# A change to a kernel

A Trainium2 kernel in raw Bass. Each change is traced through the code before it is run; then its result is given, and at the end why.

## The inputs

From the reference program:

~~~python
D_MODEL = 1024
BATCH = 1
SEQ = 512
DEPTH = 2
DEC_BATCH = 1
DEC_SEQ = 32
PAST_LEN = 512
CHUNK = 64
N_MIXERS = 2
N_GLA = (DEPTH + 1) // 2
N_DIFF = DEPTH // 2
GLA_HEADS = 4
GLA_DK = D_MODEL // 2 // GLA_HEADS
GLA_DV = D_MODEL // GLA_HEADS
GLA_RANK = 16
GLA_TAU = 16.0
GLA_IN = 2 * GLA_HEADS * GLA_DK + 2 * GLA_HEADS * GLA_DV + GLA_RANK
DIFF_HEADS = D_MODEL // 128
DIFF_HD = 64
DIFF_DV = 2 * DIFF_HD
DIFF_IN = DIFF_HEADS * (4 * DIFF_HD + DIFF_DV)
Q_BLOCK = 128
D_FF = 2816
CONV_W = 3
EPS = 1e-6
kernel_name = 'hybrid_gla_diffattn_convffn_stream_step'
~~~

The reference program's inputs, by name, type and shape:

~~~text
x_prompt: float32 [1, 512, 1024]
x_sample: float32 [1, 32, 1024]
state_gla: float32 [1, 1, 4, 128, 256]
cache_diff_k: float32 [1, 1, 512, 8, 2, 64]
cache_diff_v: float32 [1, 1, 512, 8, 128]
state_ffn_conv: float32 [2, 1, 2, 5632]
c_prompt: float32 [1, 1024]
c_sample: float32 [1, 1024]
norm_mix: float32 [2, 1024]
norm_ffn: float32 [2, 1024]
w_ada: float32 [2, 1024, 6144]
b_ada: float32 [2, 6144]
gla_w_in: float32 [1, 1024, 3088]
gla_w_alpha: float32 [1, 16, 512]
gla_b_alpha: float32 [1, 512]
gla_norm: float32 [1, 256]
gla_w_out: float32 [1, 1024, 1024]
diff_w_in: float32 [1, 1024, 3072]
diff_q_norm: float32 [1, 64]
diff_k_norm: float32 [1, 64]
diff_lambda: float32 [1, 4, 64]
diff_norm: float32 [1, 128]
diff_w_out: float32 [1, 1024, 1024]
ffn_w_in: float32 [2, 1024, 5632]
ffn_conv_w: float32 [2, 3, 5632]
ffn_conv_b: float32 [2, 5632]
ffn_w_out: float32 [2, 2816, 1024]
~~~

## The kernel

This version passes the check below. Parts that the changes do not touch are left out, as marked.

~~~python
import math
from contextlib import ExitStack
import concourse.bass as bass
from concourse import mybir
F32 = mybir.dt.float32
F32R = mybir.dt.float32r
BF16 = mybir.dt.bfloat16
U32 = mybir.dt.uint32
ALU = mybir.AluOpType
ACT = mybir.ActivationFunctionType
AX_X = mybir.AxisListType.X
P = 128
# ... lines 13 to 15 left out
BC = 256
D = 1024
KT = D // P
# ... lines 19 to 43 left out
FFN_ORDER = [("up", 0), ("up", 1), ("down", 0), ("up", 2), ("down", 1), ("up", 3), ("down", 2), ("down", 3)]
NADA = 6 * D // BC
LNEXP = "natural_log_exp_and_others"
ADA_ORDER = [(0, b) for b in range(8)] + [(0, b) for b in range(8, NADA)] + [(1, b) for b in range(NADA)]
GLA_RIDERS, FFN_RIDERS, LAST_RIDERS = list(range(8, 20)), list(range(20, 44)), list(range(44, 48))
# ... lines 49 to 51 left out
DC = D + 1
# ... lines 53 to 57 left out
for _name, _k in [("c", 2 * KT), ("norm_g", 4 * KT), ("b_ada", DEPTH * 6 * KT), ("gla_g", 2), ("d_gain", 1), ("q_gain", 1), ("k_gain", 1),
                  ("conv", 6 * DEPTH * 2 * FT)]:
    VEC[_name] = (_n, _k)
# ... lines 61 to 65 left out
for _name, _k in [("ident", P), ("sel", 2), ("cmask", P), ("bones", P), ("selm", 2 * TS), ("fold", TS), ("smask", TS), ("isc0", 1), ("isc1", 1)]:
    CST[_name] = (_n, _k)
# ... lines 68 to 70 left out
def ffn_blocks(l):
    out = []
    for kind, c in FFN_ORDER:
        out += [(kind, l, c, b) for b in range(CH[c] if kind == "up" else D // BC)]
    return out
def stream_blocks():
    out = [("qk", 0), ("v", 0), ("qk", 1), ("v", 1), ("r", 0), ("qk", 2), ("v", 2), ("r", 1), ("qk", 3), ("v", 3), ("r", 2), ("r", 3)]
    out += [("gout", b) for b in range(4)] + ffn_blocks(0)
    for p in range(NPAIR):
        out += [("dk", p), ("dq", p), ("dv", p)]
    return out + [("doutA", b) for b in range(4)] + [("doutB", 0)] + ffn_blocks(1)
BL = stream_blocks()
BN = {name: n for n, name in enumerate(BL)}
NB = len(BL)
ROW_KINDS = ("v", "dv")
ROW_BLOCKS = [n for n, name in enumerate(BL) if name[0] in ROW_KINDS]
RAW_FREED = {i: BN[("dk", 0)] if BL[n] == ("dv", 0) else ROW_BLOCKS[i - 1] for i, n in enumerate(ROW_BLOCKS) if i}
# ... lines 88 to 96 stand in the diff
PAIR_BANKS = [0, 1, 2, 3, 7, 6, 0, 1]
block_kt = lambda n: CH[BL[n][2]] if BL[n][0] == "down" else KA if BL[n][0] == "doutA" else KT
UNITS = []
for _b, _name in enumerate(BL):
    if _name[0] in ROW_KINDS:
# ... lines 102 to 110 stand in the diff
def unit_at(name, t, half):
    return BU[BN[name]][2 * t + half]
def place_units():
    bank, prev = [], []
    last, counts, small = {}, {True: 0, False: 0}, 0
    for u, (n, t, half) in enumerate(UNITS):
        kind = BL[n][0]
        if BL[n] in PAIRED:
            at = u - FIRST_U[BN[next(a for a, z in PAIRS if BL[n] in (a, z))]]
            b = at % 4 if kind in ("gout", "down") else PAIR_BANKS[at]
        elif kind == "up" and BL[n][2:] == (0, 2):
            b = (4, 5, 7, 6)[u - FIRST_U[n]]
        elif BL[n] in KMAJOR:
            b = u - FIRST_U[n]
# ... lines 125 to 130 stand in the diff
        prev.append(last.get(b))
        last[b] = u
    evac_no = [0] * len(UNITS)
    for n, name in enumerate(BL):
        if name[0] == "up" and name in PAIRED:
# ... lines 136 to 142 stand in the diff
        for u in us:
            on_act = BL[UNITS[u][0]][0] in ACT_KINDS
            counts[on_act] += 1
            evac_no[u] = counts[on_act]
# ... lines 147 to 159 stand in the diff
            low_prev.append(low_prev[n - 1])
        else:
            if n in ON_THIRD:
                hi.append((2, 0))
# ... lines 164 to 168 left out
            low.append((ring, 0))
            low_prev.append(low_last.get(ring))
            ring = (ring + 1) % 3
        hi_last[hi[n][0]] = n
        low_last[low[n][0]] = n
# ... lines 174 to 187 stand in the diff
    n = first + sum(len(pieces[w]) for w in pieces if w < which)
    return n + 1 + next(i for i, p in enumerate(pieces[which]) if p in ((m, half), (m, None)))
sq_at = lambda which, m, half: piece_count(KT, NORM_PIECES, which, m, half)
acc_at = lambda which, m, half: piece_count(KT // 2, ACC_PIECES, which, m, half)
sums_at = lambda which, half: 2 * which + half
# ... lines 193 to 198 stand in the diff
    return 6 + i % 2, 0, 6 + i % 2, BC
RIDER_AT = [rider_place(i) for i in range(NPRO)]
GLA_FILL = [
# ... lines 202 to 218 left out
DOUT_B = list(range(FIRST_U[BN[("doutB", 0)]], LAST_U[BN[("doutB", 0)]] + 1))
TAIL_A = 4
def diff_fill(p):
    us = block_units(("dv", p))[2:]
    if p + 1 < NPAIR:
        us = us + block_units(("dk", p + 1)) + block_units(("dq", p + 1)) + block_units(("dv", p + 1))[:2]
        steps = DIFF_STEPS
    else:
        us = us + DOUT_A[:-TAIL_A]
# ... lines 228 to 230 left out
class Steps:
    def __init__(self, eng, sem):
        self.eng, self.sem, self.n = eng, sem, 0
    def then(self, ins):
        self.n += 1
        ins.then_inc(self.sem, 1)
        self.eng.wait_ge(self.sem, self.n)
def hybrid_stream_step(nc, A, O):
    ctx = ExitStack()
    with ctx:
        def sb(name, shape, dt=F32, c=ctx):
            return c.enter_context(nc.sbuf_tensor(name, shape, dt))
        def sem(name):
            return ctx.enter_context(nc.semaphore(name))
# ... lines 245 to 345 left out
        pr = a_raw[:, :, 0:D].rearrange("p s (c n) -> p s c n", c=2)
# ... lines 347 to 349 left out
        def low_cols(t, n, c0, c1):
            slot, at = LOW_AT[n]
# ... lines 352 to 356 left out
        c_gla = [a_part[:, :, :].rearrange("p a b -> p (a b)"), sq_flat[:, 0:D]]
        prod_gla = oT[:, KT - 2:KT, :].rearrange("p k t -> p (k t)")[:, 0:D]
# ... lines 359 to 363 left out
        first_half, second_half = slice(0, KT * BC // 2), slice(KT * BC // 2, KT * BC)
        score_bank = lambda gu: 2 + 2 * (gu % 2)
        vec_in, cst_in, conv_in, masks_in = sem("vec_in"), sem("cst_in"), sem("conv_in"), sem("masks_in")
        first_in, first_hi_ok, first_low_ok, next_hi_ok = sem("first_in"), sem("first_hi_ok"), sem("first_low_ok"), sem("next_hi_ok")
        x_in = [sem("x_in%d" % i) for i in range(4)]
        pro_in = [sem("pro_in%d" % i) for i in range(8)]
        w_in = [sem("w_in%d" % i) for i in range(4)]
        v_raw_in = sem("v_raw_in")
        a_in = [sem("a_in%d" % i) for i in range(2)]
        crow_in, crow_one, crow_ok, arow_ok, bias_ok = (sem(x) for x in ("crow_in", "crow_one", "crow_ok", "arow_ok", "bias_ok"))
        aw_in, gla_in, lam_loaded = sem("aw_in"), sem("gla_in"), sem("lam_loaded")
        s_in = [sem("s_in%d" % i) for i in range(2)]
        kc_in = [sem("kc_in%d" % i) for i in range(2)]
        out_done = sem("out_done")
        s_stored = [sem("s_stored%d" % i) for i in range(2)]
        k_stored = [sem("k_stored%d" % i) for i in range(2)]
        v_stored = [sem("v_stored%d" % i) for i in range(2)]
        nc_stored = sem("nc_stored")
        w_hi_ok, w_lo_ok = sem("w_hi_ok"), sem("w_lo_ok")
        unit_done, evac_a, evac_d = sem("unit_done"), sem("evac_a"), sem("evac_d")
        const_ok, smp_ok, warm_ok = sem("const_ok"), sem("smp_ok"), sem("warm_ok")
        c_zero, c_ok = sem("c_zero"), sem("c_ok")
        ada_mm_ok, ada_part_ok, ada_sel_ok, ada_ok = sem("ada_mm_ok"), sem("ada_part_ok"), sem("ada_sel_ok"), sem("ada_ok")
        sq_ok, acc_ok, sums_ok, rstd_ok = sem("sq_ok"), sem("acc_ok"), sem("sums_ok"), sem("rstd_ok")
        xs_ok, h_hi_ok, h_ok = sem("xs_ok"), sem("h_hi_ok"), sem("h_ok")
        dve_step, act_step = sem("dve_step"), sem("act_step")
        aw_hi_ok, aw_ok, alow_ok, al_one, alT_ok, att_zero = (sem(x) for x in ("aw_hi_ok", "aw_ok", "alow_ok", "al_one", "alT_ok", "att_zero"))
        logit_ok, lsp_ok, logit_out, b_ok, exp_ok, qkd_ok = (sem(x) for x in (
            "logit_ok", "lsp_ok", "logit_out", "b_ok", "exp_ok", "qkd_ok"))
        kd_turned, kd_out, att_ok, att_out = (sem(x) for x in ("kd_turned", "kd_out", "att_ok", "att_out"))
        u_ok, s_ok, o_ok, o_out, o_root, on_ok, on_turned, gated = (sem(x) for x in (
            "u_ok", "s_ok", "o_ok", "o_out", "o_root", "on_ok", "on_turned", "gated"))
        up_ok, conv_ok, silu_ok, prod_ok, act_hi_ok, act_ok = (sem(x) for x in (
            "up_ok", "conv_ok", "silu_ok", "prod_ok", "act_hi_ok", "act_ok"))
        lam_ok, lam_exp, lam_done = sem("lam_ok"), sem("lam_exp"), sem("lam_done")
        hsum_ok, hlog_ok, hinv_ok, heads_ok = (sem(x) for x in ("hsum_ok", "hlog_ok", "hinv_ok", "heads_ok"))
        sc_ok, mx_ok, p_ok, a_ok, a_turned, a_out, av_ok, av_out = (sem(x) for x in (
            "sc_ok", "mx_ok", "p_ok", "a_ok", "a_turned", "a_out", "av_ok", "av_out"))
        ort_ok, od_ok, od_turned, od_hi_ok, od_out = (sem(x) for x in ("ort_ok", "od_ok", "od_turned", "od_hi_ok", "od_out"))
# ... lines 403 to 405 left out
        def _(sp):
            def load(n):
                if n >= NB:
                    return
                if LOW_PREV[n] is not None:
                    sp.wait_ge(unit_done, LAST_U[LOW_PREV[n]] + 1)
                m = block_kt(n) * BC
                sp.dma_start(low_cols(w_raw, n, 0, m), A["wst"][n, :, 0:m]).then_inc(w_in[loaded_at(n)[0]], 16)
# ... lines 414 to 441 left out
            sp.dma_start(w_raw[:, 0, second_half], A["wst"][0, :, second_half]).then_inc(w_in[0], 16)
# ... lines 443 to 454 left out
            for n in range(3, NB):
                load(n)
                raw_load(n)
                done = BL[n - 3]
# ... lines 459 to 463 left out
                if done == ("gout", 0):
# ... lines 465 to 467 left out
                if done == ("down", 0, 2, 0) or done == ("down", 1, 2, 0):
# ... lines 469 to 471 left out
                if done == ("down", 0, 3, 3):
# ... lines 473 to 475 left out
            for m in range(KT):
                sp.wait_ge(evac_d, U_EVAC[FIRST_U[BN[("down", 1, 3, m // 2)]] + 2 * (m % 2) + 1])
# ... lines 478 to 485 left out
        def _(pool):
            pool.memset(ones[:, :], 1.0).then_inc(const_ok, 1)
            pool.memset(eps[:, :], EPS).then_inc(const_ok, 1)
            def row_load(n):
                for t in range(2):
                    if n:
                        pool.wait_ge(arow_ok, 4 * (n - 1) + 2 * (t + 1))
                    if n < len(GLA_RIDERS):
                        pool.dma_start(a_raw[:, t, 0:D], A["ada_g"][n, t]).then_inc(a_in[t], 16)
# ... lines 495 to 514 left out
            def values_out(p):
                pool.wait_ge(evac_d, U_EVAC[LAST_U[BN[("dv", p)]]])
# ... lines 517 to 537 left out
            pool.dma_start(c_row[:, :, 0:D], A["c_row"].partition_broadcast(P)).then_inc(crow_in, 16)
            pool.memset(c_row[:, :, D:DC], 1.0).then_inc(crow_one, 1)
# ... lines 540 to 542 left out
            pool.wait_ge(unit_done, LAST_U[BN[("down", 0, 3, 3)]] + 1)
# ... lines 544 to 556 left out
            pool.dma_start(c_row[:, :, 0:D], A["c_row"].partition_broadcast(P)).then_inc(crow_in, 16)
            pool.memset(c_row[:, :, D:DC], 1.0).then_inc(crow_one, 1)
# ... lines 559 to 561 left out
        def _(pe):
# ... lines 563 to 567 left out
            def unit_terms(u, k):
                n, t, half = UNITS[u]
                kind = BL[n][0]
# ... lines 571 to 579 left out
                if kind == "down":
                    s = slice(0, HALF) if half == 0 else slice(HALF, W)
                    x_hi, x_lo = act_hi[:, BL[n][2] % 2, k, s], act_lo[:, BL[n][2] % 2, k, s]
                elif kind == "doutA":
# ... lines 584 to 589 left out
            def bank_free(u):
                if U_PREV[u] is not None:
                    pe.wait_ge(*freed(U_PREV[u]))
            def sample_rows(u):
                n = UNITS[u][0]
                x = h_smp if BL[n][0] == "v" else h_smp2
                pe.wait_ge(smp_ok, 1 if BL[n][0] == "v" else 2)
                pe.wait_ge(v_raw_in, 16 * (ROW_BLOCKS.index(n) + 1))
# ... lines 598 to 602 left out
            def unit(u):
                n = UNITS[u][0]
                if u == FIRST_U[n]:
                    pe.wait_ge(w_lo_ok, n + 1)
                bank_free(u)
                if BL[n][0] in ROW_KINDS and UNITS[u][1] == NPR:
                    sample_rows(u)
                    return
                kt = block_kt(n) if BL[n][0] != "doutB" else KT - KA
# ... lines 612 to 619 left out
            def units(us):
                for u in us:
                    unit(u)
            def first_block(name, stage, ks=range(KT)):
                n = BN[name]
# ... lines 625 to 631 left out
                elif n == 0 and ks[0] == KT // 2:
# ... lines 633 to 668 left out
            def first_pair(which, name):
                us = pair_units(name)
                stage = (0, 2, 3, 4)[which]
                for half in range(2):
                    if half == 0:
                        pe.wait_ge(w_lo_ok, BN[name] + 1)
# ... lines 675 to 684 left out
                    if half == 0:
                        units(us[2:4])
                    elif which == 2:
# ... lines 688 to 690 left out
                    else:
                        units(us[6:8])
            def first_tile(k, turned=None, piece=None):
# ... lines 694 to 700 left out
                elif k == KT // 2:
# ... lines 702 to 705 left out
                if turned is not None:
# ... lines 707 to 713 left out
                elif k == KT // 2:
# ... lines 715 to 718 left out
                if piece is not None:
# ... lines 720 to 777 left out
            def state_terms(h, pair):
                s = h % 2
                if pair == 0:
                    pe.wait_ge(kd_out, h + 1)
                    pe.wait_ge(*freed(LAST_U[BN[("v", h)]]))
# ... lines 783 to 814 left out
            def gla_slot(h):
                s = h % 2
                todo = iter(fill_units(h))
                def fill(step):
                    units([next(todo) for _ in range(GLA_STEPS[h][step])])
# ... lines 820 to 855 left out
            units(v0[1:])
# ... lines 857 to 859 left out
            first_block(("gout", 0), 1, range(0, 4))
            turn_outputs(GH - 1, (4, 5, 6))
            first_block(("gout", 0), 1, range(4, 8))
            units(block_units(("gout", 1)))
            us = pair_units(("gout", 2))
            units(us[0:5])
            stats(1, 0)
            units(us[5:8])
            def ffn(l):
                for kind, c in FFN_ORDER:
                    if kind == "down":
                        pe.wait_ge(act_ok, l * FT + C0[c] + CH[c])
                    for b in range(CH[c] if kind == "up" else D // BC):
# ... lines 873 to 884 stand in the diff
                if p >= NPAIR:
                    return
                n, which, piece = 6 * p + idx, idx // 3, idx % 3
                src = (sq, sqq)[which]
                us = block_units((("dk", "dq")[which], p))
# ... lines 890 to 904 left out
            def turn_heads(p, part, bank):
# ... lines 906 to 908 left out
                elif bank == 7:
# ... lines 910 to 916 left out
            def scores(gu):
# ... lines 918 to 925 left out
                pe.wait_ge(heads_ok, 6 * p + 3 + (3 if j is None else j + 1))
                if j is None:
# ... lines 928 to 944 left out
            def turn_weights(gu):
# ... lines 946 to 954 left out
                if j is None:
# ... lines 956 to 965 left out
            def values(gu):
                p, i = divmod(gu, NU)
                j, r = UNIT_ORDER[i]
                s = p % 2
                b6 = value_bank(gu)
                pe.wait_ge(a_out, gu + 1)
                if b6 == 7:
                    pe.wait_ge(av_out, gu)
                    pe.wait_ge(hlog_ok, min(6 * p + (11 if i == NU - 3 else 12), 6 * NPAIR))
                    if p:
                        pe.wait_ge(od_out, 3 * p)
                if j in (None, 0):
                    pe.wait_ge(*freed(block_units(("dv", p))[r]))
                if j is None:
                    for b in range(NPAST + 1):
                        for jj in range(2):
                            e = slice(jj * EV, (jj + 1) * EV)
                            v = vc[:, s, b, e] if b < NPAST else vd[:, s, NPR, e]
                            ins = mm(ps[jj * TS:(jj + 1) * TS, 6, 0:EV], aT[:, gu % 2, b * 2 * TS + jj * TS:b * 2 * TS + (jj + 1) * TS], v,
                                     start=(b == 0), stop=(b == NPAST), skip_group_check=True)
                    for jj in range(2):
                        ins = mm(ps[jj * TS:(jj + 1) * TS, 6, EV:2 * EV], fold, vd[:, s, NPR, jj * EV:(jj + 1) * EV], start=True, stop=True,
                                 skip_group_check=True)
                else:
                    for b in range(r + 1):
                        ins = mm(ps[:, b6, 0:EV], aT[:, gu % 2, b * P:(b + 1) * P], vd[:, s, b, j * EV:(j + 1) * EV], start=(b == 0), stop=(b == r))
                ins.then_inc(av_ok, 1)
            first_pair(2, ("dk", 0))
# ... lines 994 to 1003 left out
            for p in range(NPAIR):
                last = p == NPAIR - 1
                todo = diff_fill(p)
                for i in range(NU):
# ... lines 1008 to 1016 left out
                    units(todo[i][-1:])
# ... lines 1018 to 1021 left out
                    values(gu)
            units(DOUT_A[-TAIL_A:-TAIL_A + 2])
# ... lines 1024 to 1026 left out
            units(DOUT_A[-TAIL_A + 2:])
            units(DOUT_B[0:KT + 3])
            stats(3, 0)
            units(DOUT_B[KT + 3:])
            ffn(1)
        @block.scalar
        def _(act):
            step = Steps(act, act_step)
            A_ = act.activation
            def split(n, part=None):
                if n >= NB:
                    return
                if HI_PREV[n] is not None:
                    act.wait_ge(unit_done, LAST_U[HI_PREV[n]] + 1)
                slot, count = loaded_at(n)
                act.wait_ge(w_in[slot], count)
                m = block_kt(n) * BC
                c0, c1 = (0, m) if part is None else (part * m // 2, (part + 1) * m // 2)
                ins = act.copy(hi_cols(n, c0, c1), low_cols(w_raw, n, c0, c1))
                if part != 0:
                    ins.then_inc(w_hi_ok, 1)
            def square(which, m, half=None):
                c = PIECE_COLS[half]
                if which:
                    act.wait_ge(evac_d, U_EVAC[square_unit(which, m, 1 if half is None else half)])
                    if m >= 2:
                        act.wait_ge(acc_ok, acc_at(which, max(1, m - 2), half))
                    else:
                        act.wait_ge(h_ok, (0, H_BASE[2], H_BASE[3], H_BASE[4])[which])
                else:
                    act.wait_ge(x_in[m // 2], 16)
                A_(sq[:, m % 2, c] if which else x_squares[m], xT[:, m, c], ACT.Square).then_inc(sq_ok, 1)
# ... lines 1059 to 1065 stand in the diff
                act.wait_ge(sums_ok, which + 1)
                hv = acc[:, :].rearrange("p (a t) -> p a t", a=2)
                step.then(A_(hv, ps[:, 4:6, 0:HALF], ACT.Ln, bias=eps[:, :], scale=1.0 / D))
                A_(acc[:, :], acc[:, :], ACT.Exp, scale=-0.5).then_inc(rstd_ok, 1)
            def half_root(which, half):
                act.wait_ge(sums_ok, sums_at(which, half))
                c = PIECE_COLS[half]
                step.then(A_(acc[:, c], ps[:, 4 + half, 0:HALF], ACT.Ln, bias=eps[:, :], scale=1.0 / D))
                A_(acc[:, c], acc[:, c], ACT.Exp, scale=-0.5).then_inc(rstd_ok, 1)
            def half_modulated(which, half, ks):
                l, sub = which // 2, which % 2
                for k in ks:
                    act.wait_ge(xs_ok, XS_BASE[which] + KT * half + k + 1)
                    for grp, c in ((0, slice(0, HALF)),) if half == 0 else ((0, slice(HALF, TP)), (1, slice(TP, T))):
                        ins = A_(h_hi[:, k, c], sq[:, k % 2, c], ACT.Identity, bias=ada[:, l, 3 * sub * KT + k, grp:grp + 1])
                    ins.then_inc(h_hi_ok, 1)
# ... lines 1082 to 1095 left out
            def evacuate(u, then_split=True):
                n, t, half = UNITS[u]
                kind = BL[n][0]
                if kind not in ACT_KINDS:
                    if u == LAST_U[n] and then_split:
                        split(n + 2)
# ... lines 1102 to 1105 left out
                if kind == "qk":
                    A_(qk[:, BL[n][1] % 2, t, s], ps[:, b, 0:HALF], ACT.Identity, scale=DK ** -0.5 if t == 0 else 1.0).then_inc(evac_a, 1)
                elif kind == "r":
                    if t == 0 and half == 0 and BL[n][1] >= 2:
                        act.wait_ge(gated, BL[n][1] - 1)
                    A_(rT[:, BL[n][1] % 2, t, s], ps[:, b, 0:HALF], ACT.Silu).then_inc(evac_a, 1)
                elif kind in ("dk", "dq"):
                    p = BL[n][1]
                    squares, dst, gain_ = (sq, kT, k_gain) if kind == "dk" else (sqq, qT, st[:, 0:1])
                    if t == 0 and half == 0 and p:
                        act.wait_ge(heads_ok, 6 * p - (3 if kind == "dk" else 0))
                        if p >= 2:
                            act.wait_ge(sc_ok, NU * (p - 1))
                            if kind == "dk":
# ... lines 1120 to 1122 left out
                if u == LAST_U[n] and then_split:
                    split(n + 2)
# ... lines 1125 to 1131 left out
            ready_root()
            for k in range(KT):
                square(0, k)
# ... lines 1135 to 1148 left out
            act.wait_ge(w_in[0], 16)
# ... lines 1150 to 1156 left out
            act.wait_ge(w_in[1], 16)
# ... lines 1158 to 1189 left out
            def gla_slot(h):
# ... lines 1191 to 1209 left out
                if last:
                    act.wait_ge(gated, GH - 1)
                    act.wait_ge(unit_done, LAST_U[BN[("r", GH - 1)]] + 1)
# ... lines 1213 to 1239 left out
            split(2)
# ... lines 1241 to 1248 left out
            output_hi(oT, 4)
            output_hi(oT, 5)
            split(BN[("gout", 1)])
# ... lines 1252 to 1302 stand in the diff
                act.copy(up[:, t, 2:2 + HALF], ps[:, U_BANK[u], 0:HALF]).then_inc(evac_a, 1)
            def ffn(l):
                tile = l * 2 * FT
                gates_done = l * FT
                ub = 0
                act.wait_ge(conv_in, 16)
                act.wait_ge(crow_in, 48 + 16 * l)
                A_(c_row[:, :, 0:D], c_row[:, :, 0:D], ACT.Silu).then_inc(crow_ok, 1)
# ... lines 1311 to 1317 stand in the diff
                        continue
                    if c >= 2:
                        act.wait_ge(unit_done, LAST_U[BN[("down", l, c - 2, 3)]] + 1)
                    for b in range(CH[c]):
                        n = BN[(kind, l, c, b)]
                        j = b % 2
                        for t in range(2):
# ... lines 1325 to 1327 left out
                            if BL[n] not in PAIR_OF:
                                head_in(u0, t, l, tile)
                            elif t == 0:
# ... lines 1331 to 1343 left out
                            if t == (0 if BL[n] in PAIR_OF else 1):
                                split(n + 2)
# ... lines 1346 to 1365 left out
            def exps(gu):
# ... lines 1367 to 1374 left out
                if j is None:
# ... lines 1376 to 1384 left out
            def values_out(gu):
# ... lines 1386 to 1393 left out
                if j is None:
# ... lines 1395 to 1421 left out
            us, dv0 = pair_units(("dk", 0)), block_units(("dv", 0))
# ... lines 1423 to 1434 left out
            for p in range(NPAIR):
                last = p == NPAIR - 1
                todo = diff_fill(p)
                for i in range(NU):
# ... lines 1439 to 1447 left out
                    for u in todo[i][-1:]:
                        evacuate(u, last and i < NU - 1)
                        if not last and u == LAST_U[UNITS[u][0]]:
                            owed = UNITS[u][0] + 2
                    if last and i == NU - 2:
                        split(BN[("doutB", 0)])
# ... lines 1454 to 1458 left out
                    if owed is not None:
                        split(owed)
# ... lines 1461 to 1464 left out
            split(BN[("up", 1, 0, 0)])
            for m in range(KT):
                square(3, m, 0)
            for m in range(3):
                square(3, m, 1)
            half_root(3, 0)
            half_modulated(3, 0, (0,))
            square(3, 3, 1)
            half_modulated(3, 0, (1,))
            square(3, 4, 1)
            square(3, 5, 1)
            half_modulated(3, 0, (2,))
            square(3, 6, 1)
            square(3, 7, 1)
            half_modulated(3, 0, (3,))
            split(BN[("up", 1, 0, 1)], 0)
            half_modulated(3, 0, (4, 5))
            split(BN[("up", 1, 0, 1)], 1)
            half_modulated(3, 0, range(6, KT))
            half_root(3, 1)
            half_modulated(3, 1, range(KT))
            ffn(1)
        @block.vector
        def _(dve):
            step = Steps(dve, dve_step)
            TT, STT = dve.tensor_tensor, dve.scalar_tensor_tensor
            def low(n, part=None):
                if n >= NB:
                    return
                m = block_kt(n) * BC
                dve.wait_ge(w_hi_ok, n + 1)
                if n:
                    dve.wait_ge(w_lo_ok, n)
                c0, c1 = (0, m) if part is None else (part * m // 2, (part + 1) * m // 2)
                ins = TT(low_cols(w_lo, n, c0, c1), low_cols(w_raw, n, c0, c1), f32(hi_cols(n, c0, c1)), ALU.subtract)
                if part != 0:
                    ins.then_inc(w_lo_ok, 1)
# ... lines 1502 to 1508 left out
            def ada_rows(end=GLA_ROWS_DONE):
# ... lines 1510 to 1525 left out
                x = a_raw[:, t, 0:D] if gla else a_raw[:, t, :]
# ... lines 1527 to 1534 left out
            def make_gain(which, ks, n_ada):
                l, sub = which // 2, which % 2
                dve.wait_ge(ada_ok, min(n_ada, NPRO))
                if which:
                    dve.wait_ge(arow_ok, FFN_ROWS_DONE if which >= 2 else GLA_ROWS_DONE)
                if which == 1:
                    dve.wait_ge(bias_ok, 1)
                k0, k1 = ks
                first = (3 * sub + 1) * KT
                step.then(STT(out=gain[:, k0:k1, :], in0=ada[:, l, first + k0:first + k1, :], scalar=1.0,
                              in1=norm_g[:, 2 * sub + l, k0:k1, None].broadcast_to([P, k1 - k0, 2]), op0=ALU.add, op1=ALU.mult))
# ... lines 1546 to 1564 left out
            def half_tiles(which, half, ks):
                l, sub = which // 2, which % 2
                for k in ks:
                    if k == 0:
                        dve.wait_ge(rstd_ok, sums_at(which, half))
                        half_scaled(which, half, 0)
                    if k + 1 < KT:
                        half_scaled(which, half, k + 1)
                    dve.wait_ge(h_hi_ok, NORM_H[which] + KT * half + k + 1)
                    for grp, c in ((0, slice(0, HALF)),) if half == 0 else ((0, slice(HALF, TP)), (1, slice(TP, T))):
# ... lines 1575 to 1615 stand in the diff
            def evacuate(u, then_low=True):
                n, t, half = UNITS[u]
                kind = BL[n][0]
                if kind == "doutA":
                    b = BL[n][1]
                    stream_unit(u, 2 * b + t, half, 6 + 2, 0, unit_at(("down", 0, 3, b), t, half))
                if kind in ("v", "dv"):
                    dve.wait_ge(unit_done, u + 1)
                    dst = v_r if kind == "v" else vd
                    if kind == "dv" and t == 0 and BL[n][1] >= 2:
                        p = BL[n][1]
                        dve.wait_ge(v_stored[p % 2], 48 * (p // 2))
                        dve.wait_ge(av_ok, NU * (p - 1))
                    if kind == "v" and t == 0 and BL[n][1] >= 2:
                        dve.wait_ge(o_ok, NR * (BL[n][1] - 1))
                    dve.tensor_copy(dst[:, BL[n][1] % 2, t, :], ps[:, U_BANK[u], 0:BC]).then_inc(evac_d, 1)
                if u == LAST_U[n] and then_low:
                    low(n + 2)
# ... lines 1634 to 1636 left out
            def stream_unit(u, m, half, gate_row, junk_cols, u_before):
                l = gate_row // 6
                if u_before is not None:
                    dve.wait_ge(evac_d, U_EVAC[u_before])
                dve.wait_ge(unit_done, u + 1)
                src = ps[:, U_BANK[u], :]
                pieces = [(0, 0, HALF, 0)] if half == 0 else [(0, HALF, TP, 0), (1, TP, T, PB + junk_cols)]
                for grp, c0, c1, at in pieces:
                    ins = STT(out=xT[:, m, c0:c1], in0=src[:, at:at + c1 - c0], scalar=ada[:, l, (gate_row % 6) * KT + m, grp:grp + 1],
                              in1=xT[:, m, c0:c1], op0=ALU.mult, op1=ALU.add)
                ins.then_inc(evac_d, 1)
            def stream_out(name, gate_row, junk_cols, before, rows=False):
                for u in block_units(name):
                    n, t, half = UNITS[u]
                    m = 2 * name[-1] + t
                    u_before = None
                    if before == ("doutB",):
                        u_before = DOUT_B[KT * half + m]
                    elif before is not None:
                        u_before = unit_at(before + (name[-1],), t, half)
# ... lines 1657 to 1666 stand in the diff
            dve.memset(c_st[:, :, :], 0.0).then_inc(c_zero, 1)
            dve.wait_ge(vec_in, 16)
            for i in range(4):
                dve.wait_ge(sq_ok, 2 * i + 2)
                TT(x_squares[2 * i], x_squares[2 * i], x_squares[2 * i + 1], ALU.add).then_inc(acc_ok, 1)
            rms = (acc[:, 0:TP], acc[:, TP:T])
            def gain_of(i):
                ada_add(i)
                make_gain(0, (i, i + 1), i + 1)
# ... lines 1676 to 1718 left out
            def decayed(h):
# ... lines 1720 to 1723 left out
                dve.wait_ge(evac_a, U_EVAC[LAST_U[BN[("qk", h)]]])
# ... lines 1725 to 1765 left out
            def gated_out(h, banks):
                dve.wait_ge(on_turned, h + 1)
                dve.wait_ge(evac_a, U_EVAC[LAST_U[BN[("r", h)]]])
# ... lines 1769 to 1815 left out
            low(2)
# ... lines 1817 to 1824 left out
            low(BN[("gout", 1)], 0)
            output_lo(oT, 1, 6)
            output_lo(oT, 1, 7)
# ... lines 1828 to 1834 stand in the diff
                gates_done = l * FT
                ub = 0
                def rows(k):
# ... lines 1838 to 1840 left out
                for t in range(2):
                    dve.memset(up[:, t, 0:2], 0.0).then_inc(conv_ok, 1)
                for kind, c in FFN_ORDER:
# ... lines 1844 to 1853 stand in the diff
                        n = BN[(kind, l, c, b)]
                        j = b % 2
                        for t in range(2):
# ... lines 1857 to 1863 left out
                            if t == (0 if BL[n] in PAIR_OF else 1):
                                low(n + 2)
# ... lines 1866 to 1899 left out
            def maxima(gu):
# ... lines 1901 to 1908 left out
                if j is None:
# ... lines 1910 to 1916 left out
            def combined(gu):
# ... lines 1918 to 1923 left out
                if j is None:
# ... lines 1925 to 1936 left out
            def weights_out(gu):
# ... lines 1938 to 1942 left out
                if j is None:
# ... lines 1944 to 1962 left out
            us, dv0 = pair_units(("dk", 0)), block_units(("dv", 0))
# ... lines 1964 to 1977 left out
            for p in range(NPAIR):
                last = p == NPAIR - 1
                todo = diff_fill(p)
                for i in range(NU):
# ... lines 1982 to 1989 left out
                    for u in todo[i][:-1]:
                        evacuate(u, False)
                        owed = UNITS[u][0] + 2 if u == LAST_U[UNITS[u][0]] else owed
# ... lines 1993 to 1998 left out
                    if last and i == NU - 1:
                        low(BN[("doutB", 0)])
                    elif owed is not None:
                        low(owed)
                        owed = None
                    for u in todo[i][-1:]:
                        evacuate(u, False)
                        owed = UNITS[u][0] + 2 if u == LAST_U[UNITS[u][0]] else owed
# ... lines 2007 to 2016 left out
            low(BN[("up", 1, 0, 0)])
            evacuate(DOUT_A[-TAIL_A + 3], False)
            def last_out(us):
                for u in us:
                    n, m, half = UNITS[u]
                    stream_unit(u, m, half, 6 + 2, 0, DOUT_A[2 * m + half])
            last_out(DOUT_B[0:KT])
            make_gain(3, (0, KT), 44)
            last_out(DOUT_B[KT:KT + 4])
            half_tiles(3, 0, (0,))
            last_out(DOUT_B[KT + 4:KT + 6])
            half_tiles(3, 0, (1,))
            last_out(DOUT_B[KT + 6:])
            half_tiles(3, 0, range(2, KT))
            low(BN[("up", 1, 0, 1)])
            half_tiles(3, 1, range(KT))
            ffn(1)
def _layout(inputs):
# ... lines 2035 to 2044 left out
    for n, name in enumerate(BL):
# ... lines 2046 to 2048 left out
        elif kind == "v":
            w = gw[:, 2 * NQ + i * DV:2 * NQ + (i + 1) * DV]
        elif kind == "r":
            w = gw[:, 2 * NQ + NV + i * DV:2 * NQ + NV + (i + 1) * DV]
        elif kind == "gout":
            w = go[:, i * BC:(i + 1) * BC]
        elif kind == "doutA":
            w = do[0:KA * P, i * BC:(i + 1) * BC]
        elif kind == "doutB":
            w = np.concatenate([do[(KA + k) * P:(KA + k + 1) * P, b * BC:(b + 1) * BC] for k in range(KT - KA) for b in range(4)], axis=0)
        elif kind in ("dq", "dk", "dv"):
            c0 = ("dq", "dk", "dv").index(kind) * D + i * BC
            w = dw[:, c0:c0 + BC]
        elif kind == "up":
# ... lines 2063 to 2073 left out
    A["ada_p"] = np.ascontiguousarray(f("w_ada")[0, :, 0:2 * D].reshape(KT, P, 2, KT, P).transpose(3, 1, 0, 2, 4).reshape(NPRO, P, KT * BC))
    A["c_row"] = np.concatenate([f("c_prompt"), f("c_sample")], axis=0)
    rows = np.zeros((len(FFN_RIDERS + LAST_RIDERS), 2, P, DC), np.float32)
    for n, i in enumerate(FFN_RIDERS + LAST_RIDERS):
        l, b = ADA_ORDER[i]
        for t in range(2):
            e = slice(b * BC + t * P, b * BC + (t + 1) * P)
            rows[n, t, :, 0:D] = f("w_ada")[l][:, e].T
            rows[n, t, :, D] = f("b_ada")[l, e]
    A["ada_r"] = rows
    A["ada_g"] = np.stack([f("w_ada")[0][:, i * BC:(i + 1) * BC].T.reshape(2, P, D) for i in GLA_RIDERS])
# ... lines 2085 to 2123 left out
def kernel(**inputs):
# ... lines 2125 to 2140 left out
    y = out[0].transpose(2, 1, 0).reshape(T, D)
# ... lines 2142 to 2146 left out
~~~

## The check

Each version is built for the chip and then run in the instruction-level simulator with its race detector on. The run must end, and the outputs must be finite and agree with the reference within bounds. A version can fail by a data race, a semaphore race, a deadlock, NaN or inf, wrong values, a read of memory that it has not written, or a refusal by the build. The simulator fills memory that was never written with NaN and refuses most reads of bytes that still belong to an earlier tile.

## Change 1, to the kernel above

~~~diff
--- before.py
+++ after.py
@@ -88,9 +88,9 @@
 RAW_AFTER = {max(n, RAW_FREED[i] + 3) if i else 2: i for i, n in enumerate(ROW_BLOCKS)}
 ACT_KINDS = ("qk", "r", "up", "dq", "dk")
 KA = 2 * (NPAIR - 1)
-BEFORE_NORM = [("gout",), ("down", 0, 3)]
 KMAJOR = [("qk", 0), ("gout", 0)]
-PAIRS = [(("gout", 2), ("gout", 3)), (("down", 0, 3, 2), ("down", 0, 3, 3)), (("dk", 0), ("dq", 0))]
+QUAD = [("down", 0, 3, b) for b in range(4)]
+PAIRS = [(("gout", 2), ("gout", 3)), (("dk", 0), ("dq", 0))]
 PAIRS += [(("up", l, 0, 0), ("up", l, 0, 1)) for l in range(DEPTH)]
 PAIR_OF = {a: b for a, b in PAIRS}
 PAIRED = [x for pair in PAIRS for x in pair]
@@ -102,9 +102,11 @@
         UNITS += [(_b, r, None) for r in range(NR)]
     elif _name[0] == "doutB":
         UNITS += [(_b, m, half) for half in range(2) for m in range(KT)]
+    elif _name == QUAD[0]:
+        UNITS += [(n, t, half) for half in range(2) for n in range(_b, _b + 4) for t in range(2)]
     elif _name in PAIR_OF:
         UNITS += [(n, t, half) for half in range(2) for n in (_b, _b + 1) for t in range(2)]
-    elif _name not in PAIR_OF.values():
+    elif _name not in PAIR_OF.values() and _name not in QUAD:
         UNITS += [(_b, t, half) for t in range(2) for half in range(2)]
 BU = [sorted((u for u in range(len(UNITS)) if UNITS[u][0] == n), key=lambda u: (UNITS[u][1], UNITS[u][2] or 0)) for n in range(NB)]
 FIRST_U, LAST_U = [min(us) for us in BU], [max(us) for us in BU]
@@ -125,6 +127,8 @@
         elif kind in ("qk", "v", "r", "dq", "dk", "dv", "doutA"):
             b = small % 2
             small += 1
+        elif BL[n] in QUAD:
+            b = (u - FIRST_U[BN[QUAD[0]]]) % 4
         else:
             b = (u - FIRST_U[n]) % 4
         bank.append(b)
@@ -136,7 +140,9 @@
             us = BU[n] if name not in PAIR_OF else [BU[n][i] for i in (0, 2, 1, 3)]
         elif name in PAIR_OF:
             us = range(FIRST_U[n], FIRST_U[n] + 8)
-        elif name in PAIRED:
+        elif name == QUAD[0]:
+            us = range(FIRST_U[n], FIRST_U[n] + 16)
+        elif name in PAIRED or name in QUAD:
             us = []
         else:
             us = range(FIRST_U[n], LAST_U[n] + 1)
@@ -147,13 +153,13 @@
     return bank, prev, evac_no
 U_BANK, U_PREV, U_EVAC = place_units()
 head_bank = lambda p, idx: 6 if (p == 0 and idx in (1, 3)) or (p and idx == 5) else 7
-SHARED = BN[("down", 0, 3, 3)]
+SHARED = (BN[QUAD[1]], BN[QUAD[3]])
 ON_THIRD = {BN[("up", 0, 0, 0)]: BN[("v", GH - 1)], BN[("dk", 0)]: BN[("up", 0, 0, 0)], BN[("doutB", 0)]: BN[("dv", NPAIR - 1)]}
 def place_weights():
     hi, hi_prev, low, low_prev = [], [], [], []
     hi_last, low_last, side, ring = {}, {}, 0, 0
     for n in range(NB):
-        if n == SHARED:
+        if n in SHARED:
             hi.append((hi[n - 1][0], CH[3] * BC))
             hi_prev.append(hi_prev[n - 1])
             low.append((low[n - 1][0], CH[3] * BC))
@@ -174,14 +180,14 @@
     return hi, hi_prev, low, low_prev
 HI_AT, HI_PREV, LOW_AT, LOW_PREV = place_weights()
 def loaded_at(n):
-    if n == SHARED:
-        return 3, 16
-    return LOW_AT[n][0], 16 * sum(LOW_AT[i][0] == LOW_AT[n][0] for i in range(n + 1) if i != SHARED)
+    if n in SHARED:
+        return 3, 16 * (SHARED.index(n) + 1)
+    return LOW_AT[n][0], 16 * sum(LOW_AT[i][0] == LOW_AT[n][0] for i in range(n + 1) if i not in SHARED)
 H_BASE = (0, KT, 2 * KT, 4 * KT, 6 * KT)
 NORM_H = (0, 2 * KT, 4 * KT, 6 * KT)
 XS_BASE = (0, KT, 3 * KT, 5 * KT)
-NORM_PIECES = {w: [(m, None) for m in range(4)] + [(m, half) for half in range(2) for m in range(4, KT)] for w in (1, 2)}
-NORM_PIECES[3] = [(m, half) for half in range(2) for m in range(KT)]
+NORM_PIECES = {1: [(m, None) for m in range(4)] + [(m, half) for half in range(2) for m in range(4, KT)]}
+NORM_PIECES.update({w: [(m, half) for half in range(2) for m in range(KT)] for w in (2, 3)})
 ACC_PIECES = {w: [p for p in NORM_PIECES[w] if 1 <= p[0] < KT - 1] for w in NORM_PIECES}
 PIECE_COLS = {None: slice(0, T), 0: slice(0, HALF), 1: slice(HALF, T)}
 def piece_count(first, pieces, which, m, half):
@@ -193,6 +199,7 @@
 on_act = lambda u: BL[UNITS[u][0]][0] in ACT_KINDS
 block_units = lambda name: BU[BN[name]]
 pair_units = lambda name: list(range(FIRST_U[BN[name]], FIRST_U[BN[name]] + 8))
+QUAD_UNITS = list(range(FIRST_U[BN[QUAD[0]]], FIRST_U[BN[QUAD[0]]] + 16))
 WARM_COLS = (512, 272, 512)
 WARM_TILE = 6
 def rider_place(i):
@@ -873,12 +880,11 @@
                         name = (kind, l, c, b)
                         if name in PAIR_OF and kind == "up":
                             first_pair(1 + 2 * l, name)
-                        elif name in PAIR_OF:
-                            us = pair_units(name)
-                            units(us[0:5])
+                        elif name == QUAD[0]:
+                            units(QUAD_UNITS[0:10])
                             stats(2, 0)
-                            units(us[5:8])
-                        elif name not in PAIRED:
+                            units(QUAD_UNITS[10:16])
+                        elif name not in PAIRED and name not in QUAD:
                             units(block_units(name))
             ffn(0)
             def head_sums(p, idx):
@@ -1059,7 +1065,7 @@
             def square_unit(which, m, half):
                 if which == 3:
                     return DOUT_B[KT * half + m]
-                return unit_at({1: ("gout", m // 2), 2: ("down", 0, 3, m // 2)}[which], m % 2, half)
+                return unit_at({1: ("gout", m // 2), 2: QUAD[m // 2]}[which], m % 2, half)
             def ready_root():
                 act.preload_act_table_set(LNEXP)
             def root(which):
@@ -1252,51 +1258,63 @@
             act.wait_ge(gated, GH)
             output_hi(oT, 6)
             output_hi(oT, 7)
-            def squares_of(which, name):
-                n = BN[name + (0,)]
-                square(which, 0)
-                square(which, 1)
+            def squares_of_gout():
+                n = BN[("gout", 0)]
+                square(1, 0)
+                square(1, 1)
                 split(n + 2)
-                if which == 2:
-                    split(n + 3)
                 ready_root()
-                if which == 2:
-                    split(n + 4)
-                square(which, 2)
-                square(which, 3)
-                if which == 1:
-                    split(n + 3)
-                square(which, 4, 0)
-                if which == 1:
-                    split(n + 4)
-                square(which, 5, 0)
-                square(which, 6, 0)
-                square(which, 7, 0)
-                square(which, 4, 1)
-                half_root(which, 0)
-                if which == 1:
-                    half_modulated(which, 0, (0, 1, 2))
-                    square(which, 5, 1)
-                    half_modulated(which, 0, (3,))
-                    split(n + 5)
-                    half_modulated(which, 0, (4,))
-                    square(which, 6, 1)
-                    half_modulated(which, 0, (5, 6))
-                    square(which, 7, 1)
-                    half_modulated(which, 0, (7,))
-                else:
-                    half_modulated(which, 0, (0,))
-                    square(which, 5, 1)
-                    half_modulated(which, 0, (1, 2))
-                    square(which, 6, 1)
-                    split(n + 5, 0)
-                    half_modulated(which, 0, (3, 4))
-                    square(which, 7, 1)
-                    split(n + 5, 1)
-                    half_modulated(which, 0, range(5, KT))
-                half_root(which, 1)
-                half_modulated(which, 1, range(KT))
-            squares_of(1, ("gout",))
+                square(1, 2)
+                square(1, 3)
+                split(n + 3)
+                square(1, 4, 0)
+                split(n + 4)
+                square(1, 5, 0)
+                square(1, 6, 0)
+                square(1, 7, 0)
+                square(1, 4, 1)
+                half_root(1, 0)
+                half_modulated(1, 0, (0, 1, 2))
+                square(1, 5, 1)
+                half_modulated(1, 0, (3,))
+                split(n + 5)
+                half_modulated(1, 0, (4,))
+                square(1, 6, 1)
+                half_modulated(1, 0, (5, 6))
+                square(1, 7, 1)
+                half_modulated(1, 0, (7,))
+                half_root(1, 1)
+                half_modulated(1, 1, range(KT))
+            def squares_of_quad():
+                split(BN[QUAD[2]])
+                split(BN[QUAD[3]])
+                ready_root()
+                square(2, 0, 0)
+                square(2, 1, 0)
+                split(BN[("dk", 0)])
+                for m in range(2, KT):
+                    square(2, m, 0)
+                square(2, 0, 1)
+                half_root(2, 0)
+                square(2, 1, 1)
+                half_modulated(2, 0, (0,))
+                square(2, 2, 1)
+                half_modulated(2, 0, (1,))
+                square(2, 3, 1)
+                half_modulated(2, 0, (2,))
+                square(2, 4, 1)
+                half_modulated(2, 0, (3,))
+                square(2, 5, 1)
+                half_modulated(2, 0, (4,))
+                split(BN[("dq", 0)], 0)
+                square(2, 6, 1)
+                split(BN[("dq", 0)], 1)
+                half_modulated(2, 0, (5,))
+                square(2, 7, 1)
+                half_modulated(2, 0, (6, 7))
+                half_root(2, 1)
+                half_modulated(2, 1, range(KT))
+            squares_of_gout()
             def head_in(u, t, l, tile):
                 act.wait_ge(unit_done, u + 1)
                 act.wait_ge(conv_ok, 2 * l + 2 + max(l * 2 * FT, tile - 1))
@@ -1311,7 +1329,7 @@
                 for kind, c in FFN_ORDER:
                     if kind == "down":
                         if l == 0 and c == 3:
-                            squares_of(2, ("down", 0, 3))
+                            squares_of_quad()
                             continue
                         for b in range(D // BC):
                             split(BN[(kind, l, c, b)] + 2)
@@ -1575,41 +1593,56 @@
                         ins = STT(out=h_lo[:, k, c], in0=sq[:, k % 2, c], scalar=ada[:, l, 3 * sub * KT + k, grp:grp + 1], in1=f32(h_hi[:, k, c]),
                                   op0=ALU.add, op1=ALU.subtract)
                     ins.then_inc(h_ok, 1)
-            def stage_end(which, name, gate_row, junk_cols, before, n_ada):
+            def gout_end():
                 def out(u):
                     n, t, half = UNITS[u]
-                    b = BL[n][-1]
-                    stream_unit(u, 2 * b + t, half, gate_row, junk_cols, None if before is None else unit_at(before + (b,), t, half))
-                n = BN[name + (2,)]
-                us = pair_units(name + (2,))
+                    stream_unit(u, 2 * BL[n][-1] + t, half, 2, 0, None)
+                n = BN[("gout", 2)]
+                us = pair_units(("gout", 2))
                 for u in us[0:2]:
                     out(u)
-                if which == 1:
-                    low(n + 2)
+                low(n + 2)
                 for u in us[2:4]:
                     out(u)
-                make_gain(which, (0, KT), n_ada)
-                if which == 2:
-                    low(n + 2)
+                make_gain(1, (0, KT), 20)
                 out(us[4])
-                if which == 1:
-                    half_tiles(which, 0, (0, 1))
-                    out(us[5])
-                    half_tiles(which, 0, (2, 3))
-                    out(us[6])
-                    half_tiles(which, 0, (4, 5))
-                    out(us[7])
-                    half_tiles(which, 0, (6, 7))
-                    low(n + 3)
-                else:
-                    out(us[5])
-                    half_tiles(which, 0, (0, 1))
-                    out(us[6])
-                    half_tiles(which, 0, (2, 3))
-                    out(us[7])
-                    half_tiles(which, 0, range(4, KT))
-                    low(n + 3)
-                half_tiles(which, 1, range(KT))
+                half_tiles(1, 0, (0, 1))
+                out(us[5])
+                half_tiles(1, 0, (2, 3))
+                out(us[6])
+                half_tiles(1, 0, (4, 5))
+                out(us[7])
+                half_tiles(1, 0, (6, 7))
+                low(n + 3)
+                half_tiles(1, 1, range(KT))
+            def quad_end(before):
+                def out(us):
+                    for u in us:
+                        n, t, half = UNITS[u]
+                        b = BL[n][-1]
+                        stream_unit(u, 2 * b + t, half, 5, 2, unit_at(before + (b,), t, half))
+                us = QUAD_UNITS
+                low(BN[QUAD[2]])
+                out(us[0:2])
+                low(BN[QUAD[3]])
+                out(us[2:4])
+                low(BN[("dk", 0)])
+                out(us[4:8])
+                make_gain(2, (0, KT), 32)
+                out(us[8:11])
+                half_tiles(2, 0, (0,))
+                out(us[11:12])
+                half_tiles(2, 0, (1,))
+                out(us[12:13])
+                half_tiles(2, 0, (2,))
+                out(us[13:14])
+                half_tiles(2, 0, (3,))
+                out(us[14:15])
+                half_tiles(2, 0, (4,))
+                out(us[15:16])
+                half_tiles(2, 0, (5, 6, 7))
+                low(BN[("dq", 0)])
+                half_tiles(2, 1, range(KT))
             def output_lo(src, stage, k):
                 dve.wait_ge(h_hi_ok, H_BASE[stage] + k + 1)
                 TT(h_lo[:, k, :], src[:, k, :], f32(h_hi[:, k, :]), ALU.subtract).then_inc(h_ok, 1)
@@ -1657,10 +1690,7 @@
                     stream_unit(u, m, half, gate_row, junk_cols, u_before)
                     if rows and (t, half) != (1, 0):
                         ada_rows(FFN_ROWS_DONE)
-                if BN[name] != SHARED - 2:
-                    low(BN[name] + 2)
-                if BN[name] == SHARED - 3:
-                    low(SHARED)
+                low(BN[name] + 2)
             dve.wait_ge(const_ok, 2)
             for b in range(4):
                 dve.tensor_copy(h_lo[:, 0, b * P:(b + 1) * P], ones[:, :]).then_inc(warm_ok, 1)
@@ -1828,7 +1858,7 @@
             low(BN[("gout", 1)], 1)
             for b in range(2):
                 stream_out(("gout", b), 2, 0, None)
-            stage_end(1, ("gout",), 2, 0, None, 20)
+            gout_end()
             def ffn(l):
                 before = {0: ("gout",), 1: ("doutB",)}[l]
                 tile = l * 2 * FT
@@ -1844,10 +1874,11 @@
                     if kind == "down":
                         if c == 0:
                             dve.wait_ge(arow_ok, FIRST_GATES_DONE if l == 0 else ROWS_DONE)
-                        for b in range(2 if (l, c) == (0, 3) else D // BC):
-                            stream_out(("down", l, c, b), 6 * l + 5, 2, before, l == 0 and c < 3)
                         if (l, c) == (0, 3):
-                            stage_end(2, ("down", 0, 3), 5, 2, before, 32)
+                            quad_end(before)
+                        else:
+                            for b in range(D // BC):
+                                stream_out(("down", l, c, b), 6 * l + 5, 2, before, l == 0)
                         before = ("down", l, c)
                         continue
                     for b in range(CH[c]):
~~~

### Trace

1. The hunks, in order.
 - Constants: `BEFORE_NORM` goes, `QUAD` names the four `("down", 0, 3, b)` blocks, and their pair leaves `PAIRS`.
 - `UNITS`: 16 quad units, half-major.
 - `place_units`: quad banks `% 4`, and evacuation numbers over 16 units.
 - `SHARED`: now a tuple of `QUAD[1]` and `QUAD[3]`. It touches `w_raw`, `w_lo` and hi slots.
 - `loaded_at`: both shared blocks use `w_in[3]`, with counts 16 and 32.
 - `NORM_PIECES[2]`: all halves, which moves the counts of `sq_ok` and `acc_ok`.
 - `QUAD_UNITS`: a new list.
 - PE: 10 quad units, `stats(2, 0)`, then 6 more.
 - ACT: `square_unit`, `squares_of_gout`, `squares_of_quad`, and the call in `ffn`.
 - DVE: `gout_end`, `quad_end`, the tail of `stream_out`, and the `ffn` call.

2. Numbers for the quad. Let n0 be `QUAD[0]`'s block and f its first unit. Block n0 has units f+0, 1, 8, 9. Block n0+1 has 2, 3, 10, 11; n0+2 has 4, 5, 12, 13; n0+3 has 6, 7, 14, 15. The `LAST_U` offsets are 9, 11, 13 and 15. `BU` sorts by (t, half), so `unit_at` indexes 2t+half correctly. Unit f+i takes bank i % 4, and its predecessor from i = 4 on is f+i−4. `evac_no` counts f to f+15, and `quad_end` issues `out` over `us[0:2]`, `[2:4]`, `[4:8]`, `[8:11]` and then singles to 15, the same order. Closed.

3. Placement. `ups` of chunk c count `CH[c]`, and the old code already put two blocks of `CH[3] * BC` columns in one slot, so a pair per slot fits. With low ring slot r for n0, n0 and n0+1 are in r, n0+2 and n0+3 in r+1, `dk0` in r+2, and `dq0` in r after n0+1. The block before n0 in r is n0−3, that is `("down", 0, 2, 1)`. Slot r+1 held n0−2, `("down", 0, 2, 2)`. A shared block copies its neighbour's predecessor. Does freeing `dq0`'s slot through n0+1 also cover n0? Yes: offset 11 is after 9 in unit order, and matmuls complete in program order as the Trainium skill's TensorE page states. Closed.

4. Semaphore counts. `return 3, 16 * (SHARED.index(n) + 1)` gives n0+1 a wait of 16 and n0+3 a wait of 32, both on `w_in[3]`. The ring slots 0, 1 and 2 use the other three semaphores. Ring counts exclude both shared blocks, consistently with `load`, which increments `w_in[loaded_at(n)[0]]`. The totals are right.

5. Suspicion: can n0+3's DMA raise `w_in[3]` while the wait for 16 is still open? `load` waits only on `sp.wait_ge(unit_done, LAST_U[LOW_PREV[n]] + 1)`. For n0+1 this is the end of n0−3. For n0+3 it is the end of n0−2, because `low_prev.append(low_prev[n - 1])` copies n0+2's. SP therefore issues n0, n0+1, then after the end of n0−2 issues n0+2 and n0+3. It waits on no completion of n0+1's DMA and on nothing that ACT does with it.

6. The consumer: ACT's `down` branch runs `split(BN[(kind, l, c, b)] + 2)`. For c = 2 the blocks are n0−4 to n0−1, so b = 2 splits n0 and b = 3 splits n0+1. `split(n0+1)` waits for `HI_PREV`. With two hi sides alternating and n0 on the side of n0−2, that is `LAST_U[n0−2] + 1`, the very value that releases SP's `load(n0+2)` and `load(n0+3)`. Then `act.wait_ge(w_in[slot], count)` waits for `w_in[3] >= 16`. Neither side orders the other: n0+3's DMA may be in flight before ACT reaches its wait.

7. Could PE progress supply the order? `unit_done` at the end of n0−2 needs `w_lo_ok` only up to n0−1 (n0−2 + 1). That implies splits to n0−2, not n0+1. In the ordinary ring slots the next load into a slot waits for the slot's previous user to be multiplied, which implies its split and hence its wait on `w_in`. The first version's single shared block had `w_in[3]` alone, used once. The second user of `w_in[3]` is in another slot, so that chain is missing.

8. Could left-out SP lines between the loads supply it? Between `load(n0+1)` and `load(n0+3)` the `done` values are n0−2 and n0−1, `("down", 0, 2, 2)` and `("down", 0, 2, 3)`. The printed conditions name `("gout", 0)`, `("down", 0, 2, 0)`, `("down", 1, 2, 0)` and `("down", 0, 3, 3)`, none of them these. Lines 459 to 463 are not printed. `raw_load` is keyed by `RAW_AFTER`, and a `dk0` release lands at `dk0 + 3`, later than this. No printed line orders them.

9. Does queue order help? The Trainium skill's DMA page states that completion is not FIFO per issuing engine, and that two DMAs in flight sharing one semaphore let a wait pass before the first has fully landed. Some increments of n0+3 with part of n0+1's can reach 16, after which `act.copy(hi_cols(n, c0, c1), low_cols(w_raw, n, c0, c1))` would read `w_raw` bytes still being written. This is a wait that different increments can meet.

10. Remaining places: deadlock in the quad. ACT splits n0+2 and n0+3 first, with DVE `low(QUAD[2])` and `low(QUAD[3])` around units 0 and 1. PE needs `w_lo_ok` for n0+2 only at f+4 and n0+3 at f+6. `split(dk0)` follows `square(2, 1, 0)`, which needs evacuations 0 and 1, and DVE's `low(dk0)` follows `out(us[2:4])`. No cycle.

11. The half interleave: ACT's `half_modulated(2, 0, (0,))` follows squares of half 1 for m = 0, 1, which need units 8 and 9. DVE's `out(us[8:11])` precedes `half_tiles(2, 0, (0,))`. Middle trip: `square(2, 4, 1)` needs unit 12, output after tile 1, which needs modulation 1, issued earlier on ACT. Last trip: `square(2, 7, 1)` needs unit 15, after tile 4, which needs modulation 4, earlier on ACT. `split(dq0)` waits for offset 11, which PE issues right after `stats(2, 0)`. No cycle.

12. Squares order: ACT issues (0..7, 0) then (0..7, 1), matching the new `NORM_PIECES[2]`. The accumulating consumer is left out, so its dependence on that table is not shown. `stats(2, 0)` after ten units needs half 0 of all tiles, units 0 to 7, which are complete by then.

13. `gout_end` and `squares_of_gout` repeat the old `which == 1` arm line for line. `stream_out`'s `low(n + 2)` for `("down", 0, 2, 2)` and its successor gives n0 and n0+1, each once. Closed.

14. Weighing: the slots, counts, order of evacuation and waits all close except one. `w_in[3]` is shared by two DMAs that can be in flight together, with the wait at 16 not ordered against the second. That holds on every schedule as a missing order, and a race detector reports it even where the data lands in time. Forecast: a semaphore race on `w_in[3]`.

Verdict before the run: it fails with a semaphore race (chance of passing: 12 in 100).

### Result

The version failed with a semaphore race.

~~~text
SemaphoreRace: SP (I-204) increments semaphore 123:w_in3 from 16 to 32 and is not ordered after Activation (I-13112)'s wait for it >= 16, which can be met by SP (I-200) (incremented it to 16) and also by this update: on hardware the wait may pass after either.
~~~

## Trying a fix

Step 9, on steps 4 to 8: SP I-200 is the load of `QUAD[1]`, I-204 that of `QUAD[3]`, both on semaphore 123, `w_in3`; Activation I-13112 is the split's wait for 16. Each shared block needs its own semaphore, which leaves the prefetch unchanged.

~~~diff
--- before.py
+++ after.py
@@ -182,5 +182,5 @@
 def loaded_at(n):
     if n in SHARED:
-        return 3, 16 * (SHARED.index(n) + 1)
+        return 3 + SHARED.index(n), 16
     return LOW_AT[n][0], 16 * sum(LOW_AT[i][0] == LOW_AT[n][0] for i in range(n + 1) if i not in SHARED)
 H_BASE = (0, KT, 2 * KT, 4 * KT, 6 * KT)
@@ -375,5 +375,5 @@
         x_in = [sem("x_in%d" % i) for i in range(4)]
         pro_in = [sem("pro_in%d" % i) for i in range(8)]
-        w_in = [sem("w_in%d" % i) for i in range(4)]
+        w_in = [sem("w_in%d" % i) for i in range(5)]
         v_raw_in = sem("v_raw_in")
         a_in = [sem("a_in%d" % i) for i in range(2)]
~~~

`load` and `split` both take index and count from `loaded_at`, so `w_in[3]` and `w_in[4]` each receive one DMA and one wait for 16, with no foreign increment. Ring counts stay. The cost is one semaphore: the printed declarations give about 120, numbered from 100, well below 256. What remains is a second fault behind the first, likely in the left-out accumulation for norm 2 or the new half interleave; the placement and wait order printed show none. Chance of passing: 84 in 100.

The patched version passed the check.

The run confirms that with a semaphore each the two shared loads pass the whole check, so no second fault showed; the patched version was not run on a chip. The patch cures the fault, adds no order and costs one semaphore. The forecast's "`load` and `split` both take index and count" is off: `load` takes only the index, `w_in[loaded_at(n)[0]]`. No other printed place needs mending.

## Why change 1 failed

With two DMAs on one semaphore, an increment that a `>=` wait does not count is safe only when it is ordered after that wait, or after the increments that the wait counted. The Trainium skill's DMA page gives the ground: two DMAs in flight on one semaphore can fill each other's count.

Before the change `SHARED` was one block, so its semaphore had one load and one wait.

A chip could be harmed: the copy could read bytes of `w_raw` not yet landed (not run).

The trace in hindsight. Steps 5 to 7 decided it: SP's release of `QUAD[3]`'s load at the end of n0−2, and PE progress that implies splits only to n0−2.

Step 6's equal release value rests on the alternation of hi sides, which is left out; the finding does not need it. Step 8 rested on unprinted SP lines, and the first result settles its doubt: nothing there ordered the pair. Step 12 left the accumulating consumer open. The patched version keeps the quad's order and squares, so its pass bears out steps 10 to 12 in the simulator.

To carry over. When a change adds a second DMA to a semaphore that had one user, check that the second load's increments are ordered after the wait on the first count, or after the first load's completion; distinct thresholds such as 16 and 32 give no such order.
